# A change to a kernel

A Trainium2 kernel in Tile. Each change is traced through the code before it is run; then its result is given, and at the end why.

## The inputs

From the reference program:

~~~python
D_MODEL = 1024
BATCH = 1
SEQ = 128
DEPTH = 2
DEC_BATCH = 1
DEC_SEQ = 512
PAST_LEN = 128
N_GROUPS = 4
GROUP_W = D_MODEL // N_GROUPS
HEAD_DIM = 64
CONV_CH = GROUP_W
CONV_WIDTH = 3
SGU_W = GROUP_W
SGU_HEADS = SGU_W // HEAD_DIM
CHUNK = 128
MLA_HEADS = 4
MLA_NOPE = 64
MLA_ROPE = 32
MLA_V = GROUP_W // MLA_HEADS
MLA_Q_LORA = D_MODEL // 4
MLA_KV_LORA = D_MODEL // 8
SWA_HEADS = GROUP_W // HEAD_DIM
SWA_KV_HEADS = 2
SWA_GROUP = SWA_HEADS // SWA_KV_HEADS
SWA_WINDOW = 128
SWA_BLOCK = 128
Q_BLOCK = 128
MLP_HIDDEN = 4 * D_MODEL
GRID_W = 64
ROPE_THETA = 10000.0
EPS = 1e-6
N_MOD = 6
IN_COLS = 3 * CONV_CH + 2 * SGU_W + MLA_Q_LORA + MLA_KV_LORA + MLA_ROPE + (SWA_HEADS + 2 * SWA_KV_HEADS) * HEAD_DIM
MLA_SCALE = (MLA_NOPE + MLA_ROPE) ** -0.5
SWA_SCALE = HEAD_DIM ** -0.5
NEG_INF = -1e30
kernel_name = 'hybrid_flow_prefix_step'
~~~

The reference program's inputs, by name, type and shape:

~~~text
x_prompt: float32 [1, 128, 1024]
x_sample: float32 [1, 512, 1024]
cache_mla_ckv: float32 [1, 2, 128, 128]
cache_mla_kpe: float32 [1, 2, 128, 32]
cache_swa_k: float32 [1, 2, 128, 2, 64]
cache_swa_v: float32 [1, 2, 128, 2, 64]
c: float32 [1, 1024]
c_ctx: float32 [1024]
w_ada: float32 [2, 1024, 6144]
b_ada: float32 [2, 6144]
norm1: float32 [2, 1024]
norm2: float32 [2, 1024]
w_in: float32 [2, 1024, 2208]
conv_w: float32 [2, 3, 256]
sgu_norm: float32 [2, 256]
sgu_w: float32 [2, 4, 128, 128]
sgu_b: float32 [2, 4, 128]
mla_q_norm: float32 [2, 256]
mla_w_q_up: float32 [2, 256, 384]
mla_kv_norm: float32 [2, 128]
mla_w_kv_up: float32 [2, 128, 512]
swa_sink: float32 [2, 4]
w_out: float32 [2, 1024, 1024]
mlp_w1: float32 [2, 1024, 4096]
mlp_w2: float32 [2, 4096, 1024]
final_norm: float32 [1024]
~~~

## The kernel

This version passes the check below. Parts that the changes do not touch are left out, as marked.

~~~python
from contextlib import ExitStack
import numpy as np
import concourse.bass as bass
import concourse.tile as tile
from concourse import mybir
from concourse._compat import with_exitstack
from concourse.masks import make_identity
F32 = mybir.dt.float32
F32R = mybir.dt.float32r
BF16 = mybir.dt.bfloat16
AF = mybir.ActivationFunctionType
ALU = mybir.AluOpType
AX = mybir.AxisListType
PSUM = bass.MemoryType.PSUM
D = 1024
KT = 8
LAT = 512
CTX = 128
TOK = LAT + CTX
DEPTH = 2
HID = 4096
EPS = 1e-6
MLA_SCALE = 96 ** -0.5
SWA_SCALE = 0.125
GELU_C = 0.044715
ADA_PLAN = ((4, 4, 4), 1, (0,) * 8, (1,1,1,0,0,0,0,0))
K_FIRST = (0, 1, 2, 3, 6, 7, 4, 5)
NB = 4
POOLED = (0, 1, 2, 3)
C1 = ((1, 1), )
C2 = ((1, 1, 0), (1, 0, 0))
SIDE = ()
ORDER2 = ("sgu", "up", "ckv", "cq", "kpe", "k", "q", "v")
GELU_S = float(np.sqrt(2.0 / np.pi))
HALVES = ((0, 384), (384, 256))
REGIONS = (((0, 384, 0),), ((384, 128, 0), (512, 128, 1)))
U_SQ, U_SK, U_AC, U_AX, U_AB = 0, 2, 3, 5, 7
U_W1 = 9
U_W2 = 41
N_UNITS = 73
V_BADA, V_N1, V_N2, V_QN, V_CW, V_SB, V_END = 0, 48, 56, 64, 66, 72, 76
R_KV, R_SG, R_SINK, R_END = 0, 128, 384, 388
@with_exitstack
def step_kernel(ctx, tc, xT, wf, wt, wt3, wo1, wo2, wq, wkvs, wada, wnat, wnat2, vec, rows, fnorm, cvec, cache, kpec,
                masks, rope_s, rope_q, rope_k, o_y, o_ckv, o_kpe, o_k, o_v):
    nc = tc.nc
    const = ctx.enter_context(tc.tile_pool(name="const", bufs=1))
    lay = ctx.enter_context(tc.tile_pool(name="lay", bufs=1))
    pool_a = ctx.enter_context(tc.tile_pool(name="pa", bufs=12))
    pool_b = ctx.enter_context(tc.tile_pool(name="pb", bufs=6))
    pool_p = ctx.enter_context(tc.tile_pool(name="pp", bufs=5))
    pool_t = ctx.enter_context(tc.tile_pool(name="pt", bufs=3))
    rawp = ctx.enter_context(tc.tile_pool(name="raw", bufs=3))
    hlp = ctx.enter_context(tc.tile_pool(name="hl", bufs=4))
    t2 = ctx.enter_context(tc.tile_pool(name="t2", bufs=3))
    sm = ctx.enter_context(tc.tile_pool(name="sm", bufs=2))
    mm = ctx.enter_context(tc.tile_pool(name="mm", bufs=2, space=PSUM))
    fl = ctx.enter_context(tc.tile_pool(name="fl", bufs=2, space=PSUM))
    s2 = ctx.enter_context(tc.tile_pool(name="s2", bufs=2, space=PSUM))
    uid = [0]
    def nm(s):
        uid[0] += 1
        return f"{s}_{uid[0]}"
    turn = [0]
    def bank(s="bk", which=None):
        if which is None:
            which = turn[0]
            turn[0] ^= 1
        return (mm, fl)[which].tile([128, 512], F32, tag=("mm", "fl")[which], name=nm(s))
    def bank2(s="bk2"):
        return s2.tile([128, 2, 512], F32, tag="s2", name=nm(s))
    def ta(shape, s, dt=F32R):
        return pool_a.tile(shape, dt, tag="a", name=nm(s))
    def tb(shape, s, dt=F32R):
        return pool_b.tile(shape, dt, tag="b", name=nm(s))
    def tp(shape, s):
        return pool_p.tile(shape, F32, tag="p", name=nm(s))
    def tt(shape, s, dt=F32R):
        return pool_t.tile(shape, dt, tag="t", name=nm(s))
    def pair():
        return [ta([128, 2, TOK], "y") for _ in range(2)]
    def tmp2(shape, s):
        return t2.tile(shape, F32, tag="t2", name=nm(s))
    def f(ap):
        return ap.bitcast(F32)
    x = const.tile([128, KT, TOK], F32, name="x")
    cb = const.tile([128, 2, D], F32, name="cb")
    cs = const.tile([128, 2, KT], F32, name="cs")
    nc.sync.dma_start(out=cs, in_=cvec)
    vecs = []
    for l in range(DEPTH):
        vecs.append(const.tile([128, V_END], F32, name=f"vec{l}"))
# ... lines 93 to 95 left out
    ident = const.tile([128, 128], F32, name="ident")
    make_identity(nc, ident)
    ones = const.tile([128, 1], F32, name="ones")
    nc.vector.memset(ones, 1.0)
    mhalf = const.tile([128, 8], F32, name="mhalf")
    nc.gpsimd.memset(mhalf, -0.5)
    fn = const.tile([128, KT], F32, name="fn")
    msk = const.tile([128, 768], BF16, name="msk")
    rq = const.tile([128, TOK], F32, name="rq")
    def late_consts():
        wide = tt([128, 768], "wide", F32)
        nc.sync.dma_start(out=wide, in_=masks)
        nc.vector.tensor_copy(msk, wide)
        nc.sync.dma_start(out=vecs[1], in_=vec[1])
        nc.sync.dma_start(out=rq, in_=rope_q)
        nc.sync.dma_start(out=fn, in_=fnorm)
    ce = const.tile([128, 2, KT], F32, name="ce")
# ... lines 113 to 116 left out
    def broadcast_c():
        for g in range(2):
            for j in range(2):
                ps = bank("cb")
                for i in range(4):
                    k = 4 * j + i
                    nc.tensor.matmul(ps[:, 128 * i:128 * (i + 1)], lhsT=cs[:, g, k:k + 1].to_broadcast([128, 128]),
                                     rhs=ident, start=True, stop=True)
                nc.scalar.copy(cb[:, g, 512 * j:512 * (j + 1)], ps)
    modt = [const.tile([128, 2, 48], F32, name=f"mod{l}") for l in range(DEPTH)]
    mods = [[modt[l][:, g, :] for g in range(2)] for l in range(DEPTH)]
    gains = [[[const.tile([128, KT], F32, name=f"gain{l}{g}{n}") for n in range(2)] for g in range(2)]
             for l in range(DEPTH)]
    def ada_tile(l, ct, pool=None):
        raw = pool([128, D], "adaw", F32) if pool else rawp.tile([128, D], F32, tag="raw", name=nm("adaw"))
        nc.sync.dma_start(out=raw, in_=wada[l, ct])
        junk = bank2("junk").rearrange("p a b -> p (a b)")
        for g in range(2):
            nc.vector.tensor_tensor_reduce(
                out=raw if g else junk, in0=raw, in1=cb[:, g, :], op0=ALU.mult, op1=ALU.add, scale=1.0,
                scalar=vecs[l][:, V_BADA + ct:V_BADA + ct + 1], accum_out=mods[l][g][:, ct:ct + 1])
        v, k = divmod(ct, KT)
        if v in (1, 4):
            gain(l, v // 4, k, 1)
    def gain(l, n, k, w):
        base, c0 = (V_N1, V_N2)[n], (KT, 4 * KT)[n] + k
        for g in range(2):
            nc.vector.scalar_tensor_tensor(
                out=gains[l][g][n][:, k:k + w], in0=mods[l][g][:, c0:c0 + w], scalar=1.0,
                in1=vecs[l][:, base + k:base + k + w], op0=ALU.add, op1=ALU.mult)
    class AdaRows:
        def __init__(self, k0, nk):
            self.k0, self.nk = k0, nk
            self.ps = bank2("adar") if nk == 4 else bank("adar").rearrange("p (v n) -> p v n", v=2)
        def step(self, k, raw):
            w = 128 * self.nk
            for v in range(2):
                nc.tensor.matmul(self.ps[0:2, v, :], lhsT=cs[:, :, k], rhs=raw[:, w * v:w * v + w],
                                 start=(k == 0 and (v == 0 or self.nk == 4)),
                                 stop=(k == KT - 1 and (v == 1 or self.nk == 4)))
        def finish(self):
            k0, nk = self.k0, self.nk
            r = ta([128, 2, 128 * nk], "adas", F32)
            nc.scalar.copy(r[0:2], self.ps[0:2])
            pt = bank("adat")
            for v in range(2):
                for k in range(nk):
                    c0 = 2 * (nk * v + k)
                    nc.tensor.transpose(pt[:, c0:c0 + 2], r[0:2, v, 128 * k:128 * k + 128], ident[0:2, 0:2])
            for v in range(2):
                c0 = KT * v + k0
                nc.vector.tensor_tensor(
                    out=modt[0][:, :, c0:c0 + nk].rearrange("p g k -> p k g"),
                    in0=pt[:, 2 * nk * v:2 * nk * (v + 1)].rearrange("p (k g) -> p k g", g=2),
                    in1=vecs[0][:, V_BADA + c0:V_BADA + c0 + nk].unsqueeze(2).to_broadcast([128, nk, 2]), op=ALU.add)
            gain(0, 0, k0, nk)
    def ada_stream():
        for v in range(2, 6):
            for k in range(KT):
                yield 0, v * KT + k
        for ct in range(48):
            yield 1, ct
    ada_it = ada_stream()
    ada_block = [0]
    def ada_steps(n, pool=None):
        for _ in range(n):
            t = next(ada_it, None)
            if t is not None:
                ada_tile(*t, pool)
    def load_unit(src, n=1024, pool=False):
        raw = rawp.tile([128, 1024], F32, tag="raw", name=nm("raw"))
        nc.sync.dma_start(out=raw[:, :n], in_=src)
        hl = hlp.tile([128, 2, 1024], F32R, tag="hl", name=nm("hl"))
        nc.scalar.copy(hl[:, 0, :n], raw[:, :n])
        (nc.gpsimd if pool else nc.vector).tensor_sub(hl[:, 1, :n], raw[:, :n], f(hl[:, 0, :n]))
        return hl
    def transpose(out, src):
        nc.tensor.transpose(out, src, ident)
    def mm3(out, lhs, rhs, start, stop):
        nc.tensor.matmul(out, lhsT=lhs[0], rhs=rhs[0], start=start, stop=False)
        nc.tensor.matmul(out, lhsT=lhs[0], rhs=rhs[1], start=False, stop=False)
        nc.tensor.matmul(out, lhsT=lhs[1], rhs=rhs[0], start=False, stop=stop)
    def split(h_out, l_out, src):
        nc.scalar.copy(h_out, src)
        nc.vector.tensor_sub(l_out, src, f(h_out))
    class Norm:
        def __init__(self):
            self.rb = None
            self.s = tp([128, TOK], "ss")
        def add(self, k, t0, n, pool=False):
            if k == 0:
                nc.scalar.activation(self.s[:, t0:t0 + n], x[:, k, t0:t0 + n], AF.Square)
                return
            sq = tmp2([128, 384], "sq")
            nc.scalar.activation(sq[:, :n], x[:, k, t0:t0 + n], AF.Square)
            (nc.gpsimd if pool else nc.vector).tensor_add(self.s[:, t0:t0 + n], self.s[:, t0:t0 + n], sq[:, :n])
        def start(self):
            for k in range(KT):
                for t0, n in HALVES:
                    self.add(k, t0, n)
            self.rb = tp([128, TOK], "rbs")
            for half in range(2):
                rb = self.rstd(half)
                t0, n = HALVES[half]
                nc.scalar.copy(self.rb[:, t0:t0 + n], rb[:, :n])
        def rstd(self, half):
# ... lines 223 to 226 left out
            for i in range(nt):
                nc.tensor.matmul(ps[:, i:i + 1], lhsT=self.s[:, t0 + 128 * i:t0 + 128 * (i + 1)],
                                 rhs=ones, start=True, stop=True)
            st = sm.tile([128, 2, 4], F32, tag="nst", name=nm("nst"))
            nc.vector.tensor_scalar(out=st[:, 0, :nt], in0=ps[:, :nt], scalar1=1.0 / D, scalar2=EPS,
                                    op0=ALU.mult, op1=ALU.add)
            nc.gpsimd.tensor_tensor(out=st[:, 1, :nt], in0=st[:, 0, :nt], in1=mhalf[:, :nt], op=ALU.pow)
            for i in range(nt):
                nc.tensor.matmul(rb[:, 128 * i:128 * (i + 1)],
                                 lhsT=st[:, 1, i:i + 1].to_broadcast([128, 128]), rhs=ident,
                                 start=True, stop=True)
            return rb
    def first_modulate():
# ... lines 240 to 244 left out
        for k in range(KT):
            raw = (tb if k % 2 == 0 or k >= 6 else tt)([128, D], "adan", F32)
            nc.sync.dma_start(out=raw, in_=wnat[k])
            ar.step(k, raw)
# ... lines 249 to 276 left out
        def __init__(self, norm, l, which):
            self.norm, self.l, self.which, self.sh = norm, l, which, (0, 24)[which]
            self.h, self.rb = [None] * KT, [None] * 2
# ... lines 280 to 300 left out
        def __init__(self, norm):
            self.norm, self.rb, self.h = norm, [None] * 2, None
        def step(self, half, k):
            t0, n = HALVES[half]
            if k == 0:
                self.rb[half] = self.norm.rstd(half)
            if k % 2 == 0:
                self.y = ta([128, 2, 384], "yo", F32)
            nc.vector.scalar_tensor_tensor(out=self.y[:, k % 2, :n], in0=x[:, k, t0:t0 + n], scalar=fn[:, k:k + 1],
                                           in1=self.rb[half][:, :n], op0=ALU.mult, op1=ALU.mult)
            if k % 2:
                (nc.sync if k % 4 == 1 else nc.scalar).dma_start(out=o_y[:, k - 1:k + 1, t0:t0 + n],
                                                                 in_=self.y[:, :, :n])
    def act(h, k, t0, n):
        return h[k][:, 0, t0:t0 + n], h[k][:, 1, t0:t0 + n]
    def gate_add(ps, m, half, l, gate, norm):
        b0 = HALVES[half][0]
        for t0, n, g in REGIONS[half]:
            nc.vector.scalar_tensor_tensor(
                out=x[:, m, t0:t0 + n], in0=ps[:, t0 - b0:t0 - b0 + n],
                scalar=mods[l][g][:, gate + m:gate + m + 1], in1=x[:, m, t0:t0 + n],
                op0=ALU.mult, op1=ALU.add)
        if norm is not None:
            norm.add(m, *HALVES[half], m < 6)
    def layer(l, h, next_norm, nxt):
        vl = vecs[l]
        row = lay.tile([128, R_END], F32, tag="row", name=nm("row"))
        nc.sync.dma_start(out=row, in_=rows[l].partition_broadcast(128))
        nsink = lay.tile([128, 4], F32, tag="nsink", name=nm("nsink"))
        nc.vector.tensor_scalar_mul(nsink, row[:, R_SINK:R_SINK + 4], -1.0)
        sink = row[:, R_SINK:R_SINK + 4]
        def tm_block(srcs, kn, cols, evac):
            seq = (0, 1, 3, 2) if l == 0 else (0, 1, 2, 3)
            us = {i: load_unit(srcs[i], kn * cols) for i in seq}
            ks = [i * kn + k for i in seq for k in range(kn)]
            if l == 0:
                ada_steps(ADA_PLAN[0][ada_block[0]], tt)
                ada_block[0] += 1
            for tiles in ((0, 1, 2), (3, 4)):
                if len(tiles) == 3:
                    pss = {t: bank("tm") for t in tiles}
                else:
                    two = bank2("tm")
                    pss = {t: two[:, i, :] for i, t in enumerate(tiles)}
                for i in seq:
                    u = us[i]
                    for t in tiles:
                        for k in range(kn):
                            kk = i * kn + k
                            mm3(pss[t][:, :cols], act(h, kk, 128 * t, 128),
                                (u[:, 0, k * cols:(k + 1) * cols], u[:, 1, k * cols:(k + 1) * cols]),
                                kk == ks[0], kk == ks[-1])
                for t in tiles:
                    evac(t, pss[t])
        st = lay.tile([128, 3, 8], F32, tag="st", name=nm("st"))
        rstd = lay.tile([128, 3, 8], F32, tag="rstd", name=nm("rstd"))
        def tm_rstd(kind, tiles, width, pre=1.0):
            a, b = tiles[0], tiles[-1] + 1
            nc.vector.tensor_scalar(out=st[:, kind, a:b], in0=st[:, kind, a:b], scalar1=pre / width,
                                    scalar2=EPS, op0=ALU.mult, op1=ALU.add)
            nc.gpsimd.tensor_tensor(out=rstd[:, kind, a:b], in0=st[:, kind, a:b], in1=mhalf[:, a:b], op=ALU.pow)
        def sumsq(kind, t, src):
            junk = tmp2([128, 256], "junk")
            nc.scalar.activation(junk[:, :src.shape[-1]], src, AF.Square, accum_out=st[:, kind, t:t + 1])
        cq = tb([128, 5, 256], "cq", F32)
        ckp = tb([128, 1280], "ckp", F32)
        ckv = ckp[:, 0:640].rearrange("p (t d) -> p t d", t=5)
        kp = ckp[:, 640:1280].rearrange("p (t d) -> p t d", t=5)
        def evac_q(t, ps):
            nc.scalar.copy(cq[:, t, :], ps[:, :256])
            sumsq(0, t, ps[:, :256])
            nc.scalar.copy(kp[:, t, 0:32], ps[:, 256:288])
            if t in (2, 4):
                tiles = (0, 1, 2) if t == 2 else (3, 4)
                tm_rstd(0, tiles, 256)
                for i in tiles:
                    nc.vector.tensor_scalar_mul(cq[:, i, :], cq[:, i, :], rstd[:, 0, i:i + 1])
            if t == 4:
                nc.sync.dma_start(out=o_kpe[l], in_=kp[:, 4, 0:32])
# ... lines 380 to 395 left out
        def gelu2(out, ps):
            a = tmp2([128, 256], "ga")
            nc.scalar.activation(a, ps, AF.Square)
            nc.vector.scalar_tensor_tensor(out=a, in0=a, scalar=1.0 / GELU_C, in1=ps, op0=ALU.add, op1=ALU.mult)
            nc.scalar.activation(a, a, AF.Tanh, scale=GELU_S * GELU_C)
            nc.vector.scalar_tensor_tensor(out=out, in0=a, scalar=1.0, in1=ps, op0=ALU.add, op1=ALU.mult)
        def evac_u(t, ps):
            nc.scalar.copy(ckv[:, t, :], ps[:, 256:384])
            sumsq(1, t, ps[:, 256:384])
            gelu2(u_t[:, t, :], ps[:, :256])
            if t in (2, 4):
                tiles = (0, 1, 2) if t == 2 else (3, 4)
                tm_rstd(1, tiles, 128)
                for i in tiles:
                    nc.vector.scalar_tensor_tensor(
                        out=ckv[:, i, :], in0=ckv[:, i, :], scalar=rstd[:, 1, i:i + 1],
                        in1=row[:, R_KV:R_KV + 128], op0=ALU.mult, op1=ALU.mult)
            if t == 4:
                nc.sync.dma_start(out=o_ckv[l], in_=ckv[:, 4, :])
        kw = tb([128, 2, TOK], "kw")
        vw = tb([128, 5, 2, 2, 64], "vw")
        vctx = lay.tile([128, 128], F32, tag="vctx", name=nm("vctx"))
# ... lines 418 to 439 left out
        tm_block([wt3[l, i] for i in range(4)], 2, 288, evac_q)
        ws = load_unit(wkvs[l, :, 512:1024], 512)
        wsH, wsL = (ws[:, s, 0:512].rearrange("p (h q) -> p h q", h=4) for s in range(2))
        for hd in range(4):
            ps = bank("sgu")
            d0 = 64 * hd
            mm3(ps[:, :320], (wsH[:, hd, :], wsL[:, hd, :]),
                (vhl[0][:, :, d0:d0 + 64], vhl[1][:, :, d0:d0 + 64]), True, True)
            nc.vector.scalar_tensor_tensor(
                out=u_t[:, :, d0:d0 + 64], in0=ps[:, :320].rearrange("p (t d) -> p t d", t=5),
                scalar=vl[:, V_SB + hd:V_SB + hd + 1], in1=u_t[:, :, d0:d0 + 64],
                op0=ALU.add, op1=ALU.mult)
        fillers = [wf[l, U_SK], wf[l, U_SQ], wf[l, U_SQ + 1]]
        fillers += [wf[l, un + c] for c in range(2) for un in (U_AC, U_AX, U_AB)] + [wo1[l, m] for m in range(8)]
        loaded = []
        def next_unit():
            while fillers and len(loaded) < 2:
                src = fillers.pop(0)
                loaded.append(load_unit(src, src.shape[-1]))
            return loaded.pop(0)
        def fm_tile():
            u = next_unit()
            out = []
            for t0, n in HALVES:
                ps = bank("fm", 1)
                for k in range(KT):
                    mm3(ps[:, :n], (u[:, 0, 128 * k:128 * (k + 1)], u[:, 1, 128 * k:128 * (k + 1)]),
                        act(h, k, t0, n), k == 0, k == KT - 1)
                out.append(ps)
                if t0 == 0:
                    yield
            if l == 0:
                ada_steps(ADA_PLAN[1])
            return out
        def run(gen):
            for _ in gen:
                pass
        rs = tt([128, 2, LAT], "rs", F32)
        nc.sync.dma_start(out=rs, in_=rope_s)
        cc = tp([128, 2, 128], "cc")
        nc.sync.dma_start(out=cc, in_=cache[l, :, 1:3, :])
        qw = [tb([128, 2, TOK], "qw") for _ in range(2)]
        xc = lay.tile([128, 3, 128], F32, tag="xc", name=nm("xc"))
        split(kw[:, 0, 256:384], kw[:, 1, 256:384], cc[:, 0, :])
        split(vw[:, 2, :, 0, :], vw[:, 2, :, 1, :], cc[:, 1, :].rearrange("p (n d) -> p n d", n=2))
        def qk(i):
            pss = yield from fm_tile()
            raw, tmp = tp([128, LAT], "fr"), tp([128, LAT], "ft")
            sc = -SWA_SCALE if i < 2 else 1.0
            nc.scalar.activation(raw[:, 0:384], pss[0][:, 0:384], AF.Copy, scale=sc)
            nc.scalar.activation(raw[:, 384:LAT], pss[1][:, 0:128], AF.Copy, scale=sc)
            nc.scalar.activation(xc[:, i, :], pss[1][:, 128:256], AF.Copy, scale=sc)
            if i == 2:
                nc.sync.dma_start(out=o_k[l], in_=xc[:, 2, :])
            nc.vector.stream_shuffle(out=tmp, in_=raw, mask=[z ^ 16 for z in range(32)])
            nc.gpsimd.tensor_mul(raw, raw, rs[:, 0, :])
            nc.vector.tensor_mul(tmp, tmp, rs[:, 1, :])
            nc.vector.tensor_add(raw, raw, tmp)
            if i < 2:
                split(qw[i][:, 0, 0:LAT], qw[i][:, 1, 0:LAT], raw)
            else:
                for o, z in ((0, 0), (384, 256)):
                    split(kw[:, 0, o:o + 256], kw[:, 1, o:o + 256], raw[:, z:z + 256])
        y_sgu = pair()
        def sgu_fm():
            for c in range(2):
                for t0, n in HALVES:
                    ps = bank("sgut", 1)
                    for i in range(n // 128):
                        transpose(ps[:, 128 * i:128 * (i + 1)], u_t[:, t0 // 128 + i, 128 * c:128 * (c + 1)])
                    yield
                    nc.scalar.activation(y_sgu[c][:, 0, t0:t0 + n], ps[:, :n], AF.Copy, scale=0.5)
                    nc.vector.scalar_tensor_tensor(
                        out=y_sgu[c][:, 1, t0:t0 + n], in0=ps[:, :n], scalar=0.5,
                        in1=f(y_sgu[c][:, 0, t0:t0 + n]), op0=ALU.mult, op1=ALU.subtract)
        y_conv = pair()
        cbuf = [None] * 4
        def conv_c(c):
            pc = yield from fm_tile()
            t, y = tt([128, TOK], "ct", F32), tp([128, TOK], "cy")
            cbuf[2 * c], cbuf[2 * c + 1] = t, y
            for (t0, n), ps in zip(HALVES, pc):
                nc.scalar.copy(t[:, t0:t0 + n], ps[:, :n])
        def conv_x(c):
            t, y = cbuf[2 * c], cbuf[2 * c + 1]
            px = yield from fm_tile()
            for (t0, n), ps in zip(HALVES, px):
                nc.vector.tensor_mul(t[:, t0:t0 + n], t[:, t0:t0 + n], ps[:, :n])
            w = vl[:, V_CW + 3 * c:V_CW + 3 * c + 3]
            nc.scalar.activation(y, t, AF.Copy, scale=w[:, 1:2])
            for a, b in ((0, LAT), (LAT, TOK)):
                nc.vector.scalar_tensor_tensor(out=y[:, a + 1:b], in0=t[:, a:b - 1], scalar=w[:, 0:1],
                                               in1=y[:, a + 1:b], op0=ALU.mult, op1=ALU.add)
                nc.vector.scalar_tensor_tensor(out=y[:, a:b - 1], in0=t[:, a + 1:b], scalar=w[:, 2:3],
                                               in1=y[:, a:b - 1], op0=ALU.mult, op1=ALU.add)
        def conv_b(c):
            y = cbuf[2 * c + 1]
            pb = yield from fm_tile()
            for (t0, n), ps in zip(HALVES, pb):
                nc.vector.tensor_mul(y[:, t0:t0 + n], y[:, t0:t0 + n], ps[:, :n])
            split(y_conv[c][:, 0, :], y_conv[c][:, 1, :], y)
        y_swa = pair()
        RNG = ((0, 3), (0, 4), (1, 4), (2, 3))
        MSK = (384, 128, 128, 0)
        ORDER = ((0, 1, 2, 3), (2, 3, 4, 1))
        def finish(pv, dst, kt, r0, q0, n):
            yt = tmp2([128, 256], "yt")
            r = slice(r0, r0 + 64)
            nc.scalar.copy(yt[0:64, :n], pv[64:128, :n])
            nc.vector.tensor_add(yt[r, :n], pv[0:64, :n], yt[0:64, :n])
            split(dst[kt][r, 0, q0:q0 + n], dst[kt][r, 1, q0:q0 + n], yt[r, :n])
        PS, PTS = {}, {}
        def swa_front(i):
            hq, hf = divmod(i, 2)
            n, g = divmod(hq, 2)
            r = slice(64 * n, 64 * n + 64)
            S = bank2("S")
            P = PS[i] = [tp([128, 512], "P") for _ in range(2)]
            a = sm.tile([128, 4, 2], F32, tag="as", name=nm("as"))
            for j in range(2):
                c = 2 * hf + j
                k0, kn = RNG[c]
                w = 128 * kn
                mm3(S[:, j, :w], (qw[g][r, 0, 128 * c:128 * c + 128], qw[g][r, 1, 128 * c:128 * c + 128]),
                    (kw[r, 0, 128 * k0:128 * k0 + w], kw[r, 1, 128 * k0:128 * k0 + w]), True, True)
            for j in range(2):
                c = 2 * hf + j
                w = 128 * RNG[c][1]
                nc.vector.tensor_tensor_reduce(
                    out=P[j][:, :w], in0=S[:, j, :w], in1=msk[:, MSK[c]:MSK[c] + w], op0=ALU.add, op1=ALU.min,
                    scale=1.0, scalar=nsink[:, hq:hq + 1], accum_out=a[:, 0, j:j + 1])
                nc.scalar.activation(P[j][:, :w], P[j][:, :w], AF.Exp, scale=-1.0, bias=a[:, 0, j:j + 1],
                                     accum_out=a[:, 1, j:j + 1])
                nc.scalar.activation(a[:, 2, j:j + 1], a[:, 0, j:j + 1], AF.Exp, bias=sink[:, hq:hq + 1])
                nc.vector.tensor_add(a[:, 1, j:j + 1], a[:, 1, j:j + 1], a[:, 2, j:j + 1])
                nc.vector.reciprocal(a[:, 3, j:j + 1], a[:, 1, j:j + 1])
                nc.gpsimd.tensor_scalar(out=P[j][:, :w], in0=P[j][:, :w], scalar1=a[:, 3, j:j + 1], scalar2=1.0,
                                        op0=ALU.mult, op1=ALU.mult)
            yield
        def swa_back(i):
            hq, hf = divmod(i, 2)
            n, g = divmod(hq, 2)
            P = PS.pop(i)
            PT = [tt([128, 2, 2, 256], "PT") for _ in range(2)]
            kts = ORDER[hf]
            for b in range(2):
                ps = bank("pt", 0)
                for i in range(2):
                    kt = kts[2 * b + i]
                    js = [j for j in range(2) if 0 <= kt - RNG[2 * hf + j][0] < RNG[2 * hf + j][1]]
                    for jj, j in enumerate(js):
                        lk = kt - RNG[2 * hf + j][0]
                        transpose(ps[:, 256 * i + 128 * jj:256 * i + 128 * jj + 128],
                                  P[j][:, 128 * lk:128 * lk + 128])
                w = 512 if b == 0 else 384
                split(PT[b][:, 0].rearrange("p a b -> p (a b)")[:, :w],
                      PT[b][:, 1].rearrange("p a b -> p (a b)")[:, :w], ps[:, :w])
            yield
            pv = bank("pv", 0)
            seq = [(0, 0), (1, 0), (0, 1), (1, 1), (0, 3), (1, 3), (1, 2), (0, 2)]
            for z, (s, i) in enumerate(seq):
                kt = kts[i]
                q0, qn = (0, 256) if i < 3 else ((128, 128) if hf == 0 else (0, 128))
                lhs = vw[:, kt, n, :, :].rearrange("p s d -> p (s d)") if s == 0 else vw[:, kt, n, 0, :]
                nc.tensor.matmul(pv[0:128 if s == 0 else 64, q0:q0 + qn], lhsT=lhs, rhs=PT[i // 2][:, s, i % 2, :qn],
                                 start=(z == 0), stop=(z == len(seq) - 1))
            finish(pv, y_swa, n, 64 * g, 256 * hf, 256)
        def ctx_softmax(S, P, snk):
            a = sm.tile([128, 4, 4], F32, tag="ac", name=nm("ac"))
# ... lines 609 to 619 left out
            else:
                nc.vector.tensor_reduce(out=a[:, 0, :], in_=S, op=ALU.max, axis=AX.X, negate=True)
                for i in range(4):
                    nc.scalar.activation(P[:, i, :], S[:, i, :], AF.Exp, bias=a[:, 0, i:i + 1],
# ... lines 624 to 626 left out
        def ctx_transpose(P):
            ps = bank("ptc", 0)
            for i in range(4):
                transpose(ps[:, 128 * i:128 * i + 128], P[:, i, :])
            nc.scalar.copy(P.rearrange("p a b -> p (a b)"), ps)
        def swa_ctx_front():
            S2 = bank2("sc")
            S = [S2[:, i // 2, 128 * (i % 2):128 * (i % 2) + 128] for i in range(4)]
            for hq in range(4):
                n, g = divmod(hq, 2)
                r = slice(64 * n, 64 * n + 64)
                nc.tensor.matmul(S[hq], lhsT=xc[r, g, :], rhs=xc[r, 2, :], start=True, stop=True)
            P = PS["ctx"] = tt([128, 4, 128], "pc", F32)
            ctx_softmax(S, P, True)
            yield
        def swa_ctx_back():
            P = PS.pop("ctx")
            ctx_transpose(P)
            yield
            pv = bank("pvc", 0).rearrange("p (n q) -> p n q", n=4)
            for hq in range(4):
                n, g = divmod(hq, 2)
                nc.tensor.matmul(pv[64 * g:64 * g + 64, n, :], lhsT=vctx[:, 64 * n:64 * n + 64],
                                 rhs=P[:, hq, :], start=True, stop=True)
            for n in range(2):
                split(y_swa[n][:, 0, LAT:], y_swa[n][:, 1, LAT:], pv[:, n, :])
        def out_tile(m, half, parts, nrm):
            t0, n = HALVES[half]
            ps = bank("out", 1)
            for i, (k, u, c0) in enumerate(parts):
                mm3(ps[:, :n], (u[:, 0, c0:c0 + 128], u[:, 1, c0:c0 + 128]), act(ys, k, t0, n),
                    i == 0, i == len(parts) - 1)
            gate_add(ps, m, half, l, 16, nrm)
        def parts1(u):
            return [(k, u, 128 * k) for k in range(6)]
        def out1(m):
            parts = parts1(next_unit())
            out_tile(m, 0, parts, None)
            if m < NB:
                yield
                out_tile(m, 1, parts, None)
            if l == 0:
                ada_steps(ADA_PLAN[3][m])
        up = {}
        cqT = [ta([128, 2, TOK], "cqT") for _ in range(2)]
        def mla_cq():
            for c in range(2):
                for t0, n in HALVES:
                    ps = bank("cqt", 0)
                    for i in range(n // 128):
                        transpose(ps[:, 128 * i:128 * (i + 1)], cq[:, t0 // 128 + i, 128 * c:128 * (c + 1)])
                    g = vl[:, V_QN + c:V_QN + c + 1]
                    nc.scalar.activation(cqT[c][:, 0, t0:t0 + n], ps[:, :n], AF.Copy, scale=g)
                    nc.vector.scalar_tensor_tensor(
                        out=cqT[c][:, 1, t0:t0 + n], in0=ps[:, :n], scalar=g, in1=f(cqT[c][:, 0, t0:t0 + n]),
                        op0=ALU.mult, op1=ALU.subtract)
                    yield
        ckvT = ta([128, 2, TOK], "ckvT")
        ckx = lay.tile([128, 2, 128], F32R, tag="ckx", name=nm("ckx"))
        kx = lay.tile([128, 4, 128], F32, tag="kx", name=nm("kx"))
        qx = lay.tile([128, 4, 128], F32, tag="qx", name=nm("qx"))
        vm = [ta([128, 5, 2, 2, 64], "vm") for _ in range(2)]
        vmx = lay.tile([128, 256], F32, tag="vmx", name=nm("vmx"))
        kk = [tb([128, 2, TOK], "kk") for _ in range(2)]
        NOPE = (slice(0, 64), slice(64, 128))
        ROPE = (slice(64, 128), slice(0, 64))
        def mla_ckv():
            ckc = tmp2([128, 128], "ckc")
            nc.sync.dma_start(out=ckc, in_=cache[l, :, 0, :])
            ps = bank("ckt", 0)
            for i in range(4):
                transpose(ps[:, 128 * i:128 * i + 128], ckv[:, i, :])
            split(ckvT[:, 0, 0:LAT], ckvT[:, 1, 0:LAT], ps)
            split(ckvT[:, 0, LAT:TOK], ckvT[:, 1, LAT:TOK], ckc)
            yield
            ps = bank("ckt", 0)
            transpose(ps[:, 0:128], ckv[:, 4, :])
            split(ckx[:, 0, :], ckx[:, 1, :], ps[:, 0:128])
            yield
        def mla_kpe():
            kpc = tmp2([128, 128], "kpc")
            nc.sync.dma_start(out=kpc, in_=kpec[l])
            ps = bank("kpt", 0)
            for i in range(4):
                transpose(ps[:, 128 * i:128 * i + 128], kp[:, i, :])
            for i in range(2):
                r = ROPE[i]
                split(kk[i][r, 0, 0:LAT], kk[i][r, 1, 0:LAT], ps[r, :])
                split(kk[i][r, 0, LAT:], kk[i][r, 1, LAT:], kpc[r, :])
            yield
            ps = bank("kpt", 0)
            transpose(ps[:, 0:128], kp[:, 4, :])
            for i in range(2):
                for hd in (i, i + 2):
                    nc.scalar.copy(kx[ROPE[i], hd, :], ps[ROPE[i], 0:128])
            yield
        def mla_v():
            for t in range(6):
                ps = bank("vup", 0)
                mm3(ps[:, :256], (ckvT[:, 0, 128 * t:128 * t + 128], ckvT[:, 1, 128 * t:128 * t + 128]) if t < 5
                    else (ckx[:, 0, :], ckx[:, 1, :]),
                    (up["kv"][:, 0, 256:512], up["kv"][:, 1, 256:512]), True, True)
                if t < 5:
                    for i in range(2):
                        split(vm[i][:, t, :, 0, :], vm[i][:, t, :, 1, :],
                              ps[:, 128 * i:128 * i + 128].rearrange("p (h d) -> p h d", h=2))
                else:
                    nc.scalar.copy(vmx, ps[:, :256])
                yield
        def mla_k(pair):
            w = tuple(up["kv"][:, s, 128 * pair:128 * pair + 128] for s in range(2))
            for t0, n in HALVES:
                ps = bank("kup", 0)
                mm3(ps[:, :n], w, (ckvT[:, 0, t0:t0 + n], ckvT[:, 1, t0:t0 + n]), True, True)
                for i in range(2):
                    r = NOPE[i]
                    split(kk[i][r, 0, t0:t0 + n], kk[i][r, 1, t0:t0 + n], ps[r, :n])
                yield
            ps = bank("kx", 0)
            mm3(ps[:, 0:128], w, (ckx[:, 0, :], ckx[:, 1, :]), True, True)
            for i in range(2):
                nc.scalar.copy(kx[NOPE[i], 2 * pair + i, :], ps[NOPE[i], 0:128])
            yield
        def mla_q(pair, qq):
            for t0, n in HALVES:
                e = min(t0 + n, LAT) - t0
                pq = [bank("qup", 0) for _ in range(2)]
                for z in (1, 0):
                    for k in range(2):
                        c0 = 512 * k + 256 * pair + 128 * z
                        mm3(pq[z][:, :n], (up["q"][:, 0, c0:c0 + 128], up["q"][:, 1, c0:c0 + 128]),
                            (cqT[k][:, 0, t0:t0 + n], cqT[k][:, 1, t0:t0 + n]), k == 0, k == 1)
                rot = tmp2([128, 384], "rot")
# ... lines 760 to 773 left out
        def mla_front(i):
            hd, hf = divmod(i, 2)
            ke, qq = kk[hd % 2], qqs[hd]
            P = PS[i] = [tp([128, TOK], "Pm") for _ in range(2)]
            a = sm.tile([128, 4, 2], F32, tag="as", name=nm("as"))
            for j in range(2):
                c = 2 * hf + j
                S = bank2("S")
                for z in range(2):
                    mm3(S[:, z, :320], (qq[:, 0, 128 * c:128 * c + 128], qq[:, 1, 128 * c:128 * c + 128]),
                        (ke[:, 0, 320 * z:320 * z + 320], ke[:, 1, 320 * z:320 * z + 320]), True, True)
                nc.vector.tensor_reduce(out=a[:, 0, j:j + 1], in_=S[:, :, :320], op=ALU.max, axis=AX.XY, negate=True)
                nc.scalar.activation(P[j].rearrange("p (a b) -> p a b", a=2), S[:, :, :320], AF.Exp,
                                     bias=a[:, 0, j:j + 1], accum_out=a[:, 1, j:j + 1])
# ... lines 788 to 791 left out
        def mla_back(i):
            hd, hf = divmod(i, 2)
            P = PS.pop(i)
            PT = [tt([128, 2, 2, 256], "PTm") for _ in range(3)]
# ... lines 796 to 807 left out
            pv = bank("pv", 0)
            seq = [(s, kt) for kt in range(4) for s in range(2)] + [(1, 4), (0, 4)]
            for z, (s, kt) in enumerate(seq):
                v = vm[hd // 2][:, kt, hd % 2]
                lhs = v.rearrange("p s d -> p (s d)") if s == 0 else v[:, 0, :]
                nc.tensor.matmul(pv[0:128 if s == 0 else 64, 0:256], lhsT=lhs, rhs=PT[kt // 2][:, s, kt % 2, :],
                                 start=(z == 0), stop=(z == len(seq) - 1))
            finish(pv, y_mla, hd // 2, 64 * (hd % 2), 256 * hf, 256)
        def mla_ctx_front():
            S = bank2("sc")[:, 0, :].rearrange("p (h k) -> p h k", h=4)
            for hd in range(4):
                nc.tensor.matmul(S[:, hd, :], lhsT=qx[:, hd, :], rhs=kx[:, hd, :], start=True, stop=True)
            P = PS["ctx"] = tp([128, 4, 128], "pc")
            ctx_softmax(S, P, False)
            yield
        def mla_ctx_back():
            P = PS.pop("ctx")
            ctx_transpose(P)
            yield
            pv = bank("pvc", 0).rearrange("p (n q) -> p n q", n=4)
            for hd in range(4):
                r0 = 64 * (hd % 2)
                nc.tensor.matmul(pv[r0:r0 + 64, hd // 2, :], lhsT=vmx[:, 64 * hd:64 * hd + 64],
                                 rhs=P[:, hd, :], start=True, stop=True)
            for n in range(2):
                split(y_mla[n][:, 0, LAT:], y_mla[n][:, 1, LAT:], pv[:, n, :])
        qqs = [None] * 4
        def q_pair(pair):
            for i in range(2):
                qqs[2 * pair + i] = (tb if pair == 0 else ta)([128, 2, LAT], "qq")
            yield from mla_q(pair, qqs[2 * pair:2 * pair + 2])
        y_mla = []
        def side():
            yield from qk(1)
            yield
            for c in range(2):
                yield from conv_c(c)
                yield
                yield from conv_x(c)
                yield
                yield from conv_b(c)
                yield
            for piece in SIDE:
                if piece in later:
                    run(later.pop(piece)())
                    yield
        def pairs(fronts, backs, fill, counts):
            run(fronts[0])
            for i, back in enumerate(backs):
                if i + 1 < len(fronts):
                    run(fronts[i + 1])
                n = counts[i % len(counts)]
                for z in range(len(n)):
                    for _ in range(n[z]):
                        next(fill, None)
                    next(back, None)
                run(back)
        def load_up():
            up["kv"] = load_unit(wkvs[l, :, 0:512], 512)
            up["q"] = load_unit(wq[l])
            yield
        later = dict(sgu=sgu_fm, up=load_up, ckv=mla_ckv, cq=mla_cq, kpe=mla_kpe, k=lambda: mla_k(0),
                     q=lambda: q_pair(0), v=mla_v)
        run(qk(2))
        run(qk(0))
        s_ = side()
        pairs([swa_front(i) for i in range(7)] + [swa_ctx_front(), swa_front(7)],
              [swa_back(i) for i in range(7)] + [swa_ctx_back(), swa_back(7)], s_, C1)
        run(s_)
        for piece in ORDER2:
            if piece in later:
                run(later.pop(piece)())
        y_mla.extend(tb([128, 2, TOK], "ymla") for _ in range(2))
        ys = y_conv + y_sgu + y_swa + y_mla
        def side2():
            for m in range(8):
                yield from out1(m)
                yield
        def second():
            run(mla_k(1))
            run(q_pair(1))
            yield from mla_front(4)
        s_ = side2()
        pairs([mla_front(i) for i in range(4)] + [second(), mla_front(5), mla_ctx_front(), mla_front(6), mla_front(7)],
              [mla_back(i) for i in range(6)] + [mla_ctx_back(), mla_back(6), mla_back(7)], s_, C2)
        run(s_)
        norm2 = Norm()
        mod = Modulate(norm2, l, 1)
        uo = [load_unit(wo2[l, i]) for i in range(2)]
        def parts2(m):
            return [(6 + k, uo[m // 4], 512 * k + 128 * (m % 4)) for k in range(2)]
        def out2(m, half, parts):
            out_tile(m, half, parts, norm2)
        for m in range(8):
            out2(m, 0, parts2(m))
        for m in range(NB):
            out2(m, 1, parts2(m))
        done = 0
        for m in range(NB, 8):
            out2(m, 1, parts1(load_unit(wo1[l, m], 768)) + parts2(m))
            while m > NB and done * (7 - NB) < 6 * (m - NB):
                mod.step(0, done)
                done += 1
        mod.step(0, 6)
        mod.step(0, 7)
        h2 = mod.h
        def mlp1_tile(u, ui, half):
            t0, n = HALVES[half]
            ps = bank("w1")
            for k in range(KT):
                mm3(ps[:, :n], (u[:, 0, 128 * k:128 * (k + 1)], u[:, 1, 128 * k:128 * (k + 1)]),
                    act(h2, k, t0, n), k == 0, k == KT - 1)
            r, q = tp([128, 384], "rr")[:, :n], tp([128, 384], "rq")[:, :n]
            hh = ui[:, 0, t0:t0 + n]
            nc.scalar.activation(r, ps[:, :n], AF.Relu)
            nc.gpsimd.tensor_mul(q, r, r)
            nc.scalar.activation(hh, r, AF.Square)
            nc.vector.tensor_sub(ui[:, 1, t0:t0 + n], q, f(hh))
        def mlp1(j):
            ut = [(ta if j % 2 == 0 else tb)([128, 2, TOK], "u") for _ in range(4)]
            if j == 0:
                us = [load_unit(wf[l, U_W1 + i], pool=i in POOLED) for i in range(4)]
                for half in range(2):
                    for i in range(4):
                        mlp1_tile(us[i], ut[i], half)
                        if half == 0 and i == 0:
                            for k in range(KT):
                                mod.step(1, k)
            else:
                for i in range(4):
                    u = load_unit(wf[l, U_W1 + 4 * j + i])
                    for half in range(2):
                        mlp1_tile(u, ut[i], half)
                    if l == 0:
                        ada_steps(2 if j == 1 else 1)
            return ut
        def mlp2_tile(ut, u, m, half, nrm):
            t0, n = HALVES[half]
            ps = bank("w2")
            for k in range(4):
                c0 = 256 * k + 128 * (m % 2)
                mm3(ps[:, :n], (u[:, 0, c0:c0 + 128], u[:, 1, c0:c0 + 128]), act(ut, k, t0, n), k == 0, k == 3)
            gate_add(ps, m, half, l, 40, nrm)
        def mlp2(j, ut):
            if j < 7:
                for i in range(4):
                    u = load_unit(wf[l, U_W2 + 4 * j + i])
                    for m in (2 * i, 2 * i + 1):
                        for half in range(2):
                            mlp2_tile(ut, u, m, half, None)
                    if l == 0:
                        ada_steps(1)
            else:
                us = [load_unit(wf[l, U_W2 + 4 * j + i]) for i in range(4)]
                for m in range(8):
                    mlp2_tile(ut, us[m // 2], m, 0, next_norm)
                for m in range(8):
                    mlp2_tile(ut, us[m // 2], m, 1, next_norm)
                    if m >= 2:
                        nxt.step(0, m - 2)
# ... lines 968 to 981 left out
def _rope(dim):
    rows = LAT // 64
    row = np.repeat(np.arange(rows, dtype=np.float32), 64)
    col = np.tile(np.arange(64, dtype=np.float32), rows)
# ... lines 986 to 994 left out
def _fm(v):
    return np.swapaxes(v.reshape(v.shape[:-1] + (-1, 128)), -1, -2)
def _units(w, kts, cols):
    return w.reshape(kts, 128, cols).transpose(1, 0, 2).reshape(128, kts * cols)
def _pack(inp):
    c = np.ascontiguousarray
# ... lines 1001 to 1003 left out
    w_in = inp["w_in"]
    ab, ac, ax, u, v, cq, ckv, kpe, sq, sk, sv = np.split(
        w_in, np.cumsum([256, 256, 256, 256, 256, 256, 128, 32, 256, 128]), axis=-1)
    wf = np.empty((DEPTH, N_UNITS, 128, 1024), np.float32)
    wt = np.empty((DEPTH, 2, 4, 128, 768), np.float32)
    wt3 = np.empty((DEPTH, 4, 128, 576), np.float32)
# ... lines 1010 to 1013 left out
    for l in range(DEPTH):
        s4 = sq[l].reshape(D, 2, 2, 64)
        for g in range(2):
            wf[l, U_SQ + g] = _units(s4[:, :, g, :].reshape(D, 128), KT, 128)
        wf[l, U_SK] = _units(sk[l], KT, 128)
        for i in range(2):
            s = slice(128 * i, 128 * i + 128)
            wf[l, U_AC + i] = _units(ac[l][:, s], KT, 128)
            wf[l, U_AX + i] = _units(ax[l][:, s], KT, 128)
            wf[l, U_AB + i] = _units(ab[l][:, s], KT, 128)
        w = inp["w_out"][l]
        w = np.concatenate([w[0:512], w[768:1024], w[512:768]])
# ... lines 1026 to 1029 left out
        for m in range(32):
            wf[l, U_W1 + m] = _units(inp["mlp_w1"][l][:, 128 * m:128 * m + 128], KT, 128)
        for j in range(8):
            for i in range(4):
                wf[l, U_W2 + 4 * j + i] = _units(
                    inp["mlp_w2"][l][512 * j:512 * j + 512, 256 * i:256 * i + 256], 4, 256)
        b0 = np.concatenate([u[l], ckv[l]], axis=-1)
        b1 = np.concatenate([v[l], sv[l]], axis=-1)
        b2 = np.concatenate([cq[l], kpe[l]], axis=-1)
        for i in range(4):
            s = slice(256 * i, 256 * i + 256)
# ... lines 1041 to 1051 left out
        wkvs[l, :, 512:] = inp["sgu_w"][l].transpose(2, 0, 1).reshape(128, 512)
    a["wo1"], a["wo2"], a["wf"], a["wt"], a["wt3"], a["wq"], a["wkvs"] = wo1, wo2, wf, wt, wt3, wq, wkvs
    wa = inp["w_ada"][0].reshape(KT, 128, 6, D)
    a["wnat"] = c(wa[:, :, 0:2, 0:512].reshape(KT, 128, D))
# ... lines 1056 to 1068 left out
    a["kpec"] = c(np.tile(inp["cache_mla_kpe"][0].transpose(0, 2, 1), (1, 4, 1)))
# ... lines 1070 to 1086 left out
_ORDER = ["xT", "wf", "wt", "wt3", "wo1", "wo2", "wq", "wkvs", "wada", "wnat", "wnat2", "vec", "rows", "fnorm", "cvec", "cache", "kpec",
          "masks", "rope_s", "rope_q", "rope_k"]
_OUTS = [(128, KT, TOK), (DEPTH, 128, 128), (DEPTH, 128, 32), (DEPTH, 128, 128), (DEPTH, 128, 128)]
def kernel(**inputs):
# ... lines 1091 to 1095 left out
    for name in _ORDER:
        arr = packed[name]
        arrays[f"in_{name}"] = arr
        args.append(nc.dram_tensor(f"in_{name}", arr.shape, mybir.dt.from_np(arr.dtype), kind="ExternalInput").ap())
    for i, shape in enumerate(_OUTS):
        args.append(nc.dram_tensor(f"out_{i}", shape, F32, kind="ExternalOutput").ap())
    with tile.TileContext(nc) as tc:
        step_kernel(tc, *args)
    res = _run(nc, [arrays], core_ids=[0]).results[0]
    y, ckv, kpe, k, v = (res[f"out_{i}"] for i in range(5))
    yt = y.transpose(2, 1, 0).reshape(TOK, D)
    return (np.ascontiguousarray(yt[LAT:])[None], np.ascontiguousarray(yt[:LAT])[None], ckv[None], kpe[None],
            np.ascontiguousarray(k.transpose(0, 2, 1)).reshape(DEPTH, 128, 2, 64)[None],
            v.reshape(DEPTH, 128, 2, 64)[None])
~~~

## The check

Each version is built for the chip and then run in the instruction-level simulator with its race detector on. The run must end, and the outputs must be finite and agree with the reference within bounds. A version can fail by a data race, a semaphore race, a deadlock, NaN or inf, wrong values, a read of memory that it has not written, or a refusal by the build. The simulator fills memory that was never written with NaN and refuses most reads of bytes that still belong to an earlier tile. Tile gives a tile its slot at its first write; tiles of one tag take their slots in the order in which the code first writes them, while other ready work may be reordered; a deadlock over slots is found when the kernel is built. The race detector takes semaphore waits and drains, with what follows from them, as order. Queue order serves between TensorE's matmuls and transposes, except in the row-tile case below; on another engine it does not order a compute instruction's write after an earlier compute instruction's read, whatever the distance. It also counts as data races, when nothing orders them, two engines on one PSUM bank and 32-partition quadrant, reads included; two matmuls from different row tiles of one tiling mode into one bank and quadrant; and two Pool instructions in which different Q7 cores both read or both write the same 16 partitions, the cores being counted from each operand's start partition. A wait on an engine's compute instruction covers its earlier compute instructions. Most reads of SBUF or PSUM bytes last written under another tensor's name are refused, padding included.

## Change 1, to the kernel above

~~~diff
--- before.py
+++ after.py
@@ -23,14 +23,10 @@
 MLA_SCALE = 96 ** -0.5
 SWA_SCALE = 0.125
 GELU_C = 0.044715
-ADA_PLAN = ((4, 4, 4), 1, (0,) * 8, (1,1,1,0,0,0,0,0))
 K_FIRST = (0, 1, 2, 3, 6, 7, 4, 5)
 NB = 4
-POOLED = (0, 1, 2, 3)
-C1 = ((1, 1), )
+C1 = ((1, 1),)
 C2 = ((1, 1, 0), (1, 0, 0))
-SIDE = ()
-ORDER2 = ("sgu", "up", "ckv", "cq", "kpe", "k", "q", "v")
 GELU_S = float(np.sqrt(2.0 / np.pi))
 HALVES = ((0, 384), (384, 256))
 REGIONS = (((0, 384, 0),), ((384, 128, 0), (512, 128, 1)))
@@ -177,7 +173,6 @@
         for ct in range(48):
             yield 1, ct
     ada_it = ada_stream()
-    ada_block = [0]
     def ada_steps(n, pool=None):
         for _ in range(n):
             t = next(ada_it, None)
@@ -331,11 +326,10 @@
         sink = row[:, R_SINK:R_SINK + 4]
         def tm_block(srcs, kn, cols, evac):
             seq = (0, 1, 3, 2) if l == 0 else (0, 1, 2, 3)
-            us = {i: load_unit(srcs[i], kn * cols) for i in seq}
+            us = {i: load_unit(srcs[i], kn * cols, l == 0) for i in seq}
             ks = [i * kn + k for i in seq for k in range(kn)]
             if l == 0:
-                ada_steps(ADA_PLAN[0][ada_block[0]], tt)
-                ada_block[0] += 1
+                ada_steps(4, tt)
             for tiles in ((0, 1, 2), (3, 4)):
                 if len(tiles) == 3:
                     pss = {t: bank("tm") for t in tiles}
@@ -469,7 +463,7 @@
                 if t0 == 0:
                     yield
             if l == 0:
-                ada_steps(ADA_PLAN[1])
+                ada_steps(1)
             return out
         def run(gen):
             for _ in gen:
@@ -665,8 +659,8 @@
             if m < NB:
                 yield
                 out_tile(m, 1, parts, None)
-            if l == 0:
-                ada_steps(ADA_PLAN[3][m])
+            if l == 0 and m < 3:
+                ada_steps(1)
         up = {}
         cqT = [ta([128, 2, TOK], "cqT") for _ in range(2)]
         def mla_cq():
@@ -847,10 +841,6 @@
                 yield
                 yield from conv_b(c)
                 yield
-            for piece in SIDE:
-                if piece in later:
-                    run(later.pop(piece)())
-                    yield
         def pairs(fronts, backs, fill, counts):
             run(fronts[0])
             for i, back in enumerate(backs):
@@ -865,18 +855,16 @@
         def load_up():
             up["kv"] = load_unit(wkvs[l, :, 0:512], 512)
             up["q"] = load_unit(wq[l])
-            yield
-        later = dict(sgu=sgu_fm, up=load_up, ckv=mla_ckv, cq=mla_cq, kpe=mla_kpe, k=lambda: mla_k(0),
-                     q=lambda: q_pair(0), v=mla_v)
         run(qk(2))
         run(qk(0))
         s_ = side()
         pairs([swa_front(i) for i in range(7)] + [swa_ctx_front(), swa_front(7)],
               [swa_back(i) for i in range(7)] + [swa_ctx_back(), swa_back(7)], s_, C1)
         run(s_)
-        for piece in ORDER2:
-            if piece in later:
-                run(later.pop(piece)())
+        run(sgu_fm())
+        load_up()
+        for piece in (mla_ckv(), mla_cq(), mla_kpe(), mla_k(0), q_pair(0), mla_v()):
+            run(piece)
         y_mla.extend(tb([128, 2, TOK], "ymla") for _ in range(2))
         ys = y_conv + y_sgu + y_swa + y_mla
         def side2():
@@ -926,7 +914,7 @@
         def mlp1(j):
             ut = [(ta if j % 2 == 0 else tb)([128, 2, TOK], "u") for _ in range(4)]
             if j == 0:
-                us = [load_unit(wf[l, U_W1 + i], pool=i in POOLED) for i in range(4)]
+                us = [load_unit(wf[l, U_W1 + i], pool=True) for i in range(4)]
                 for half in range(2):
                     for i in range(4):
                         mlp1_tile(us[i], ut[i], half)
~~~

### Trace

**Step 1, the hunks in order.**
- Constants: `ADA_PLAN`, `POOLED`, `SIDE` and `ORDER2` go. `C1` keeps its value `((1, 1),)`.
- `ada_block` goes.
- `tm_block`: `load_unit` gets a third argument `l == 0`. This moves the low-part subtraction of an "hl" tile (bufs 4) from Vector to Pool in layer 0. The `ada_steps` count becomes 4.
- `fm_tile`: the count becomes 1.
- `out1`: `ada_steps(1)` under `m < 3`.
- `side`: the loop over `SIDE` goes.
- `load_up` loses its `yield`, and `later` goes. The pieces are called directly.
- `mlp1`: `pool=True` for four units.

**Step 2, removed names.** Does a printed line still use one? `ADA_PLAN[0]`, `[1]` and `[3]` were read in `tm_block`, `fm_tile` and `out1`, all replaced. `ADA_PLAN[2]` has no printed reader. `POOLED` was read only in `mlp1`, and there i runs 0..3, every value of which lay in `(0, 1, 2, 3)`. `later` was read in `side` and in the loop over `ORDER2`, both removed. The left-out parts of `first_modulate`, `step` and the end of `step_kernel` cannot be checked for these names, so the verdict does not rest on them.

**Step 3, the ada counts.** Does the stream hand out the same tiles at the same places? It yields 32 tiles for layer 0 (v = 2..5), then 48 for layer 1. The three blocks of layer 0 took `(4, 4, 4)[0..2]`; one printed call is `tm_block([wt3...], 2, 288, evac_q)`, the others lie in left-out lines. Each now takes 4. If there were a fourth, the old code would have indexed past a tuple of three, and it passed, so there are at most three. `fm_tile` runs for qk(2), qk(0), qk(1) and six conv pieces: nine, one each, unchanged. `out1` took `(1,1,1,0,0,0,0,0)[m]`: m = 0, 1, 2 give one, m = 3 gives none, m = 7 gives none. `m < 3` is the same table. Each `mods` column is therefore written at the same place in the code as before, ahead of its first reader.

**Step 4, direct calls in place of `later`.** Does any piece run early, late or never? The tuple `(mla_ckv(), mla_cq(), mla_kpe(), mla_k(0), q_pair(0), mla_v())` only creates generators, since each body holds a `yield` or `yield from`; for `mla_q` this shows in the surrounding `yield from mla_q(...)`. No body starts before `run` reaches it. `mla_k` reads `up["kv"]` in its body, at its first `next`, and by then `load_up()` has run as a plain function. Without its `yield` it executes both loads at the call. If it had stayed a generator the call would do nothing, but the diff removes that `yield`, so both dictionary entries exist.

The order is sgu, up, ckv, cq, kpe, k, q, v, identical to `ORDER2`. `run(sgu_fm())` exhausts the generator: c = 0 and 1, both halves, with the split after each yield included. `qqs[0]` and `qqs[1]` are set in `q_pair(0)` before `mla_front(0)` is run. The first writes of `tb` tiles follow the same order, so "b" slots are claimed as before.

**Step 5, `side`.** The loop over an empty tuple yielded nothing, so `fill` has the same number of yields. In `pairs`, `next(fill, None)` advances identically with `C1`; bank turns through `bank("fm", 1)` stay put.

**Step 6, the moved subtraction.** The line is `(nc.gpsimd if pool else nc.vector).tensor_sub(hl[:, 1, :n], raw[:, :n], f(hl[:, 0, :n]))`. The positional argument lands on `pool` in `load_unit(src, n=1024, pool=False)`, and `l == 0` is a Python boolean. Operands: `raw` is SBUF F32 [128, n], `f(hl[:, 0])` is SBUF viewed as F32, and the output is SBUF F32R. None lies in PSUM, which Pool cannot touch. For the printed block n = 2 * 288 = 576, below 1024. The same instruction form with F32R output on Pool is issued in `mlp1` for n = 1024, so builder acceptance is exercised in both layers of the old version.

Are the values different? The subtraction is fp32 on both engines; the Trainium skill's GPSIMD page says the ordinary elementwise path computes in fp32. With operands this close, the difference is small and each engine forms it in fp32. The low part keeps its accuracy.

**Step 7, who writes the bytes.** First trip, i = 0: the DMA on Sync writes `raw[:, :n]`, `nc.scalar.copy` writes `hl[:, 0, :n]`, Pool reads both and writes `hl[:, 1, :n]`, then TensorE reads `u[:, 1, k*cols:(k+1)*cols]` up to kn * cols = n. No column beyond n is read. The Scalar-to-Pool and Pool-to-TensorE dependencies are tracked through the tile accesses, since there is no critical section here; Tile generates those waits.

**Step 8, slots.** "raw" has 3 slots. Trips i = 0, 1, 3 take them. The fourth load (i = 2) needs the first slot, whose accessors are the DMA, Scalar copy and now Pool subtraction. Does that subtraction wait on anything later? It needs only its own hl tile. The "hl" tag has 4 slots: four tiles fit one block. The next block's first tile waits for the previous block's matmuls, which need `h` and free banks; banks free through `evac`, whose printed forms run on Scalar and Vector, with `tm_rstd` using a Pool `pow`. Could Pool's queue place the next block's subtraction ahead of that `pow` and form a cycle? The subtraction's hl slot is first written by the Scalar copy, which must already hold its slot. A tile's first write is scheduled only when ready and with a slot granted, and a granted slot depends on releases of earlier accessors. The old block's matmuls over tiles (3, 4) come after the evacuations' bank reads, yet these use `bank2`, and the `pow` in `tm_rstd` reads `st`, not a bank. Thus the last matmuls that read `us` do not depend on the `pow`, and the next subtraction closes no loop.

**Step 9, Pool against its neighbours.** Could two Pool instructions use different Q7 cores on the same 16 partitions? Every operand of the new subtractions starts at partition 0 and spans 128, so core k serves 16k..16k+15 on reads and the write alike. Neighbours such as `tensor_tensor` with `mhalf` and the `make_identity` output `ident` also sit on 128-partition tiles starting at 0. Reuse of a raw slot by the next DMA is a write after a Pool read, and needs a semaphore wait; the release of the tile covers all its accessors, Pool included. Vector's shared port with Pool costs time only.

**Step 10, space.** No tile shape, tag or `bufs` changes, hence no growth.

**Step 11, weighing.** Most hunks fold constants into identical counts and order. The riskiest new access is the layer-0 Pool write of `hl[:, 1, :n]` between Scalar's copy and TensorE's reads. It is closed by `load_unit`'s own line, with legal SBUF operands and tracked tiles. No fault is found in the printed lines; what remains is a left-out use of a removed name or a scheduling surprise. The forecast is that the version passes.

Verdict before the run: it passes the check (chance of passing: 94 in 100).

### Result

The version passed the check.

## Why change 1 passed

A near version read memory that it had not written, or went out of bounds:

~~~text
RuntimeError: Attempt to read data for sbuf tensor gain001_125 (id: 21) accessed memory that's uninitialized
~~~

From that version to this one (the hunks that bear on the fault; 7 others are left out):

~~~diff
--- before.py
+++ after.py
@@ -24,12 +24,8 @@
 SWA_SCALE = 0.125
 GELU_C = 0.044715
-ADA_PLAN = ((4, 4, 4), 1, (0,) * 8, (1,0,0,0,0,0,0,0))
 K_FIRST = (0, 1, 2, 3, 6, 7, 4, 5)
 NB = 4
-POOLED = (0, 1, 2, 3)
-C1 = ((1, 1), )
+C1 = ((1, 1),)
 C2 = ((1, 1, 0), (1, 0, 0))
-SIDE = ()
-ORDER2 = ("sgu", "up", "ckv", "cq", "kpe", "k", "q", "v")
 GELU_S = float(np.sqrt(2.0 / np.pi))
 HALVES = ((0, 384), (384, 256))
@@ -666,6 +660,6 @@
                 yield
                 out_tile(m, 1, parts, None)
-            if l == 0:
-                ada_steps(ADA_PLAN[3][m])
+            if l == 0 and m < 3:
+                ada_steps(1)
         up = {}
         cqT = [ta([128, 2, TOK], "cqT") for _ in range(2)]
~~~

The place that could break is the count of `ada_steps` tiles before `Modulate(norm2, l, 1)` reads the layer 0 gains. `ada_stream` yields v = 2..5, eight columns each, so v = 4, which calls `gain(l, v // 4, k, 1)`, sits at positions 16 to 23. Positions 0 to 23 must be consumed: 24 tiles. Layer 0 draws 4 in each of three `tm_block` calls (two of the calls are on left-out lines; the old tuple `(4, 4, 4)` has three entries), 1 in each of nine `fm_tile` calls, and 1 each for m = 0, 1, 2 in `out1`: 12 + 9 + 3 = 24, with none to spare.

`if l == 0 and m < 3:` keeps this equal to the old `(1,1,1,0,0,0,0,0)`. The near version had `(1,0,0,0,0,0,0,0)`: 22 tiles, so columns 6 and 7 of `gain001` (layer 0, g = 0, n = 1) were not yet written when the modulation ran. Its message names `gain001_125` as uninitialized; it names no column, and the reading line in `step` is left out, so `mod.step(0, 6)` as the reader is likely. The deciding rule, no read of unwritten memory, is the checker's and appears in the message; the counts come from the code.

On a chip. No chip run of this version is shown, and a pass in the simulator leaves that open.

The trace in hindsight. Step 3 decided it: it compared the draws of the three callers that had read `ADA_PLAN` with the old table and found them identical, `m < 3` included. It did not sum them to 24 or show that the margin is zero; it leaned on equality with the passing kernel, which was enough here. Step 2 and step 3 rest partly on left-out lines, for other uses of removed names and for the number of `tm_block` calls. The pass settles these for the build and simulator, along with step 8's doubt about a slot deadlock and step 6's about the Pool subtraction being accepted.

To carry over. When a table of background work counts is folded into constants, sum the draws made before each consumer and compare with the stream position of the last column it reads; here 24 are needed and 24 are drawn.
